# A change to a kernel

A Trainium2 kernel in raw Bass. Each change is traced through the code before it is run; then its result is given, and at the end why.

## The inputs

From the reference program:

~~~python
D_MODEL = 1024
BATCH = 1
SEQ = 1024
DEPTH = 1
D_MIX = 2 * D_MODEL
D_SSM = D_MIX // 2
SSM_HEAD_DIM = 64
SSM_HEADS = D_SSM // SSM_HEAD_DIM
SSM_GROUPS = 2
SSM_HEADS_PER_GROUP = SSM_HEADS // SSM_GROUPS
D_STATE = 128
D_CONV = 5
CHUNK = 128
D_XBC = D_SSM + 2 * SSM_GROUPS * D_STATE
D_ATTN = D_MIX - D_SSM
ATTN_HEADS = 8
ATTN_HEAD_DIM = D_ATTN // ATTN_HEADS // 2
ATTN_V_DIM = 2 * ATTN_HEAD_DIM
Q_BLOCK = 128
D_IN_PROJ = D_SSM + D_XBC + 2 * SSM_HEADS + 4 * D_ATTN
ALPHA = (2.0 * DEPTH) ** 0.25
BETA = (8.0 * DEPTH) ** -0.25
LN_EPS = 1e-5
RMS_EPS = 1e-5
_first_inputs = first_inputs
_narrow_inputs = first_inputs
CHUNK_2 = 64
D_MIX_2 = D_MODEL
HEAD_DIM = 64
GROUP_W = D_MIX_2 // 4
A_GROUPS = GROUP_W // HEAD_DIM
A_BLOCK = 128
B_HEADS = GROUP_W // HEAD_DIM
B_PREV_CHUNKS = 8
B_BAND = (B_PREV_CHUNKS + 1) * CHUNK_2
REL_CLIP = 128
C_HEADS = GROUP_W // HEAD_DIM
IDX_HEADS = 8
IDX_DIM = 64
TOPK_MAX = 256
T5_BUCKETS = 32
T5_MAX_DIST = 128
N_MEM = 256
def setup_inputs(seed=0):
    out = dict(first_inputs(seed))
    for name, value in second_inputs(seed + 1).items():
        if name != "x":
            out[name + "_2"] = value
    for name, value in third_inputs(seed + 2).items():
        if name != "x":
            out[name + "_3"] = value
    return out
def setup_inputs(seed=0):
    import zlib
    import numpy as np
    out = dict(_drawn_inputs(seed))
    spreads = {}
    factors = {'sinks_3': 2.82, 'norm_mlp_g_3': 2.714}
    for name, (base, spread) in spreads.items():
        noise = np.random.default_rng([zlib.crc32(name.encode()), seed]).standard_normal(out[name].shape)
        drawn = base * np.exp(spread * noise) if base else spread * noise
        out[name] = __import__('jax').numpy.asarray(drawn.astype(out[name].dtype))
    for name, factor in factors.items():
        out[name] = (out[name] * factor).astype(out[name].dtype)
    return out
~~~

## The kernel

This version passes the check below. Parts that the changes do not touch are left out, as marked.

~~~python
import math
from contextlib import ExitStack
import concourse.bass as bass
from concourse import mybir
P = 128
D = 1024
S = 1024
ST = S // P
KT = D // P
F32 = mybir.dt.float32
F32R = mybir.dt.float32r
ALU = mybir.AluOpType
# ... lines 13 to 58 left out
TAKEN_OVER = {
# ... lines 60 to 66 left out
    "wn_sc": ("conv_silu", 12), "wn_shift": ("conv_turned", 10), "wn_exp": ("conv_out", 10), "wn_turned": ("sc_tri", 16),
    "wn_copied": ("sc_exp", 16), "wn_av": ("sc_M", 16), "wn_y": ("sc_y", 16), "wn_ms": ("sc_yadd", 16), "wn_root": ("sc_yn", 8),
    "wn_z": ("sc_ms", 8), "wn_den": ("sc_rms", 8), "wn_sink": ("qk_hi", 32), "wn_sunk": ("qk_lo", 32),
# ... lines 70 to 76 left out
    def at(self, name, n):
        return self[name], n + (TAKEN_OVER[name][1] if name in TAKEN_OVER else 0)
# ... lines 79 to 85 left out
    def __init__(self, S, name, lanes, order=()):
        self.sems, self.values, self.n = [S[f"{name}{i}"] for i in range(lanes)], [0] * lanes, 0
        self.order = list(order)
        self.at = {x: (self.sems[i % lanes], 16 * (i // lanes + 1)) for i, x in enumerate(self.order)}
# ... lines 90 to 97 left out
        self.at[name] = (self.sems[lane], self.values[lane])
# ... lines 99 to 102 left out
        self.nc, self.prefix, self.at, self.end = nc, prefix, start, end
# ... lines 104 to 130 left out
def natural(pe, out, xT, st, w, c0, n, more=()):
# ... lines 132 to 157 left out
def norm_scale(K, v, s, out, src, g, b):
    K.vs.mark(v.reciprocal(s[:, 14:15], s[:, 14:15]))
    K.vs.mark(v.scalar_tensor_tensor(out, src, s[:, 12:13], g, ALU.subtract, ALU.mult))
# ... lines 161 to 166 left out
def square_scale(K, v, s, out, src, g):
    K.vs.mark(v.reciprocal(s[:, 1:2], s[:, 1:2]))
# ... lines 169 to 179 left out
    sp, S, L, dr, m = K.sp, K.S, K.loads, K.dr, K.p1
# ... lines 181 to 195 left out
    for st in range(1, 5):
# ... lines 197 to 211 left out
    a, S, m = K.a, K.S, K.p1
# ... lines 213 to 216 left out
def split_lo(K, item):
    v, S, m = K.v, K.S, K.p1
    v.wait_ge(S["nw_hi"], item + 1)
    v.tensor_tensor(m.wlo[item % 4], m.stage[item % 2], m.whi[item % 4], ALU.subtract).then_inc(S["nw_lo"], 1)
def dve_norm(K):
    v, S, m = K.v, K.S, K.p1
# ... lines 223 to 225 left out
    def front(st):
        v.wait_ge(*K.loads[("x", st)])
        norm_stats(K, v, K.stat[st], m.x[st % 3]).then_inc(S["ln_var"], 1)
    def turned_lo(st):
        v.wait_ge(S["ln_hi"], st + 1)
        cols = slice(st * P, (st + 1) * P)
        v.tensor_tensor(K.hTlo[:, :, cols], by_k(K.pair[3]), K.hThi[:, :, cols], ALU.subtract).then_inc(S["ln_lo"], 1)
# ... lines 233 to 240 left out
    def normed(st):
# ... lines 242 to 247 left out
        s, h = K.stat[st], m.h[st % 3]
        K.vs.mark(v.scalar_tensor_tensor(h, m.x[st % 3], s[:, 12:13], m.ln_g, ALU.subtract, ALU.mult))
# ... lines 250 to 258 left out
    for st in range(1, ST):
# ... lines 260 to 266 left out
        w, st = n // ST, n % ST
        if st in (2, 4) and w + 1 < len(NAT) and 2 * (w + 1) + (st == 4) >= 4:
# ... lines 269 to 272 left out
    a, S, m = K.a, K.S, K.p1
# ... lines 274 to 280 left out
    for st in range(ST):
# ... lines 282 to 285 left out
        if st in (4, 5):
# ... lines 287 to 290 left out
        w, st = n // ST, n % ST
# ... lines 292 to 297 left out
    pe, S, m = K.pe, K.S, K.p1
    pe.wait_ge(*K.loads["eye"])
    def job(n, part):
        w, st = n // ST, n % ST
# ... lines 302 to 331 left out
def pool_norm(K):
    g, S, m = K.g, K.S, K.p1
# ... lines 334 to 340 left out
    for st in range(ST):
        g.wait_ge(S["ln_var"], st + 1)
        s = K.stat[st][:, 14:15]
# ... lines 344 to 356 left out
    for st in range(ST - 3, ST):
# ... lines 358 to 379 left out
def dve_item(K, n):
# ... lines 381 to 383 left out
    K.v.tensor_tensor(K.it_lo[n % 2], K.it_stage[n % 2], K.it_hi[n % 2], ALU.subtract).then_inc(K.S["it_lo"], 1)
# ... lines 385 to 395 left out
    sp, S, L, dr, m = K.sp, K.S, K.loads, K.dr, K.p2
# ... lines 397 to 414 left out
    pe, S, m = K.pe, K.S, K.p2
# ... lines 416 to 458 left out
def act_conv(K):
    a, S, m = K.a, K.S, K.p2
# ... lines 461 to 469 left out
    for r in range(14):
# ... lines 471 to 498 left out
        if r == 2:
# ... lines 500 to 502 left out
            a.activation(u, u, ACT.Exp, scale=-1.0).then_inc(S["dt_u"], 1)
            a.wait_ge(*K.loads["A_log0"])
            a.wait_ge(*K.loads["A_log1"])
            a.activation(K.A32, K.A32, ACT.Exp).then_inc(S["A_exp"], 1)
        if r == 8:
            a.wait_ge(S["cum_sub"], 1)
            a.activation(K.carry, K.bank[7][:, 0:256].rearrange("p (s n) -> p s n", s=ST), ACT.Exp).then_inc(S["steps"], 1)
            a.activation(K.to_end, K.to_end, ACT.Exp).then_inc(S["steps"], 1)
            a.activation(K.from_start, K.cum, ACT.Exp).then_inc(S["steps"], 1)
def dve_conv(K):
    v, S, vs, m = K.v, K.S, K.vs, K.p2
    def then(instruction):
        vs.mark(instruction)
        v.wait_ge(vs.sem, vs.n)
# ... lines 517 to 526 left out
    def time_steps():
        v.wait_ge(S["dt_u"], 1)
        then(v.tensor_scalar(z, u, 2.0, None, ALU.add))
        then(v.reciprocal(z, z))
        then(v.tensor_tensor(z, z, u, ALU.mult))
        then(v.tensor_tensor(z2, z, z, ALU.mult))
        then(v.tensor_scalar(dt, z2, 1.0 / 19, 1.0 / 17, ALU.mult, ALU.add))
        for n in range(15, 0, -2):
            then(v.tensor_tensor(dt, dt, z2, ALU.mult))
            then(v.tensor_scalar(dt, dt, 1.0 / n, None, ALU.add))
            if n in (13, 7, 3):
                yield
        then(v.tensor_tensor(dt, dt, z, ALU.mult))
        then(v.tensor_scalar(V, V, 0.0, None, ALU.max))
        then(v.scalar_tensor_tensor(dt, dt, 2.0, V, ALU.mult, ALU.add))
        v.wait_ge(S["A_exp"], 1)
        then(v.tensor_scalar(K.A32, K.A32, -1.0, None, ALU.mult))
# ... lines 544 to 547 left out
    for r in range(12):
        tile = CONV_TILES[r]
        if r == 8:
            v.wait_ge(S["cum_mm"], 1)
            sums = K.bank[6][:, 0:256].rearrange("p (d s h) -> p s d h", d=2, s=ST)
            then(v.tensor_copy(K.cum.rearrange("p s (d h) -> p s d h", d=2), sums))
            v.tensor_tensor(K.to_end, K.bank[7][:, 0:256].rearrange("p (s n) -> p s n", s=ST), K.cum, ALU.subtract).then_inc(S["cum_sub"], 1)
# ... lines 555 to 561 left out
        for j in range(TAPS):
            tap = K.convw[:, tile, j:j + 1]
            if j == 0:
                then(v.tensor_scalar(acc, raw[:, 0:S_LEN], tap, None, ALU.mult))
            elif j < TAPS - 1:
                then(v.scalar_tensor_tensor(acc, raw[:, j:j + S_LEN], tap, acc, ALU.mult, ALU.add))
# ... lines 568 to 584 left out
    g, S, m = K.g, K.S, K.p2
# ... lines 586 to 603 left out
        at = []
# ... lines 605 to 613 left out
    pe, S = K.pe, K.S
# ... lines 615 to 626 left out
    a, S, qk = K.a, K.S, K.p3.qk
# ... lines 628 to 636 left out
def dve_quarters(K, ks):
    v, S = K.v, K.S
    for k in ks:
        x = k // 2
        if k % 2:
# ... lines 642 to 645 left out
            if k // 4 % 2 == 0:
                v.scalar_tensor_tensor(lo, K.bank[x % 2], HD ** -0.5, hi, ALU.mult, ALU.subtract).then_inc(S["qk_lo"], 1)
            else:
                v.tensor_tensor(lo, K.bank[x % 2], hi, ALU.subtract).then_inc(S["qk_lo"], 1)
# ... lines 650 to 652 left out
    sp, S, L, m = K.sp, K.S, K.loads, K.p3
# ... lines 654 to 701 left out
    pe, S, m = K.pe, K.S, K.p3
# ... lines 703 to 708 left out
    pe, S, m = K.pe, K.S, K.p3
# ... lines 710 to 794 left out
def act_scan(K):
    a, S, m = K.a, K.S, K.p3
# ... lines 797 to 805 left out
    def exps(c, gr):
# ... lines 807 to 810 left out
        a.activation(m.E.rearrange("p h l -> p (h l)"), K.pair[1], ACT.Exp).then_inc(S["sc_exp"], 1)
    def diagonal(c):
        a.wait_ge(S["sc_rms"], c + 1)
        for gr in range(GROUPS):
            last = a.activation(m.diag[gr], K.eye, ACT.Copy, scale=K.stat[c][:, 2 + gr:3 + gr])
# ... lines 816 to 824 left out
    a.activation(K.lam[:, 0:2], K.lam[:, 0:2], ACT.Exp).then_inc(S["lam_exp"], 1)
# ... lines 826 to 850 left out
def pool_scan(K):
    g, S, m = K.g, K.S, K.p3
# ... lines 853 to 889 left out
    for c in range(ST + 1):
        if c < ST - 1:
            scaled(ST + c)
        if c:
            s = K.stat[c - 1][:, 2:4]
# ... lines 895 to 904 left out
    v, S, lq = K.v, K.S, K.p4.lq
# ... lines 906 to 909 left out
def lambda_sum(K):
    v, lam = K.v, K.lam
    v.wait_ge(K.S["lam_exp"], 1)
    K.vs.mark(v.tensor_tensor(lam[:, 2:3], lam[:, 1:2], lam[:, 0:1], ALU.subtract))
    v.wait_ge(K.vs.sem, K.vs.n)
    K.vs.mark(v.tensor_scalar(lam[:, 2:3], lam[:, 2:3], -LAM_INIT, None, ALU.add))
def dve_scan(K):
    v, S, vs, m = K.v, K.S, K.vs, K.p3
    conv_over(K, v)
    def then(instruction):
        vs.mark(instruction)
        v.wait_ge(vs.sem, vs.n)
# ... lines 922 to 926 left out
    def faded(use, ch, d):
        v.wait_ge(S["sc_m"], K.misc_order.index(use) + 1)
        then(v.tensor_tensor(flat(m.state), flat(m.state), per_head(K.carry, ch, d), ALU.mult))
# ... lines 930 to 958 left out
    def gated(c):
        y, s = m.y[c % 2], K.stat[c]
        v.wait_ge(S["sc_yadd"], 2 * c + 2)
        v.wait_ge(*K.loads[("zg", c)])
        then(v.tensor_tensor(y, y, m.zg, ALU.mult))
# ... lines 964 to 969 left out
    vs.mark(v.tensor_tensor(K.below, K.lower, K.eye, ALU.subtract))
    vs.mark(v.tensor_tensor(K.above, K.upper, K.eye, ALU.subtract))
    v.wait_ge(S["dtA_hi"], 1)
    v.wait_ge(vs.sem, vs.n)
    v.tensor_tensor(K.dtA_lo, K.dtA, K.dtA_hi, ALU.subtract).then_inc(S["dtA_lo"], 1)
# ... lines 975 to 997 left out
    for c in range(ST + 1):
# ... lines 999 to 1011 left out
        if c < ST:
# ... lines 1013 to 1017 left out
            if c:
                v.wait_ge(S["sc_misc"], K.misc_order.index(("off", c)) + 1)
                then(v.tensor_tensor(m.y[c % 2], m.y[c % 2], m.yb, ALU.add))
# ... lines 1021 to 1033 left out
    S = K.S
# ... lines 1035 to 1044 left out
    sp, S, L, dr, m = K.sp, K.S, K.loads, K.dr, K.p4
# ... lines 1046 to 1078 left out
    pe, S, m = K.pe, K.S, K.p4
# ... lines 1080 to 1131 left out
def act_att(K):
    a, S, m = K.a, K.S, K.p4
    for r in range(UNITS + 6):
        u = r - 4
        if 0 <= u < UNITS:
# ... lines 1137 to 1139 left out
            a.activation(m.junk, K.bank[u % 2][:, 0:P], ACT.Square, accum_out=K.stat[u % 12][:, 7:8]).then_inc(S["att_sq"], 1)
# ... lines 1141 to 1146 left out
        for i, mp in enumerate((m.map0[r % 3], m.map1[r % 2])):
            if r < UNITS:
                s = K.stat[r % 12]
                a.wait_ge(S["att_shift"], 2 * r + i + 1)
                a.activation(mp, mp, ACT.Exp, bias=s[:, i:i + 1], scale=-1.0, accum_out=s[:, 2 + i:3 + i]).then_inc(S["att_exp"], 1)
# ... lines 1152 to 1160 left out
def dve_att(K):
    v, S, vs, m = K.v, K.S, K.vs, K.p4
    def then(instruction):
        vs.mark(instruction)
        v.wait_ge(vs.sem, vs.n)
    for r in range(UNITS + 6):
        if r < UNITS:
            h, t = r // ST, r % ST
            if t == 0:
# ... lines 1170 to 1173 left out
                then(v.tensor_scalar(m.dist, m.dist, 0.5 if h else -0.5, None, ALU.mult))
            x0 = S_LEN - P - t * P
            s = K.stat[r % 12]
# ... lines 1177 to 1184 left out
        if 0 <= u < UNITS:
            s = K.stat[u % 12]
# ... lines 1187 to 1189 left out
        if 0 <= u < UNITS:
            s, m0, m1 = K.stat[u % 12], m.map0[u % 3], m.map1[u % 2]
            v.wait_ge(S["att_exp"], 2 * u + 2)
            vs.mark(v.reciprocal(s[:, 4:5], s[:, 3:4]))
            then(v.tensor_scalar(s[:, 6:7], s[:, 2:3], s[:, 2:3], LN_EPS, ALU.mult, ALU.mult))
            then(v.scalar_tensor_tensor(s[:, 5:6], s[:, 4:5], s[:, 2:3], K.lam[:, 2:3], ALU.mult, ALU.mult))
            v.scalar_tensor_tensor(m0, m1, s[:, 5:6], m0, ALU.mult, ALU.add).then_inc(S["att_mix"], 1)
        u = r - 4
        if 0 <= u < UNITS:
# ... lines 1199 to 1206 left out
            v.scalar_tensor_tensor(m.out[u % 2], K.bank[u % 2][:, 0:P], K.stat[u % 12][:, 8:9], gate_place(K, h)[:, t], ALU.mult, ALU.mult).then_inc(S["att_y"], 1)
        if 0 <= r - GROUP_ROUND - 2 < 6:
            dve_group_step(K, *divmod(r - GROUP_ROUND - 2, 3))
def pool_att(K):
    g, S, m = K.g, K.S, K.p4
    for u in range(UNITS + 1):
        if u < UNITS:
            s = K.stat[u % 12][:, 8:9]
# ... lines 1215 to 1224 left out
    S = K.S
# ... lines 1226 to 1232 left out
    sp, S, L, m = K.sp, K.S, K.loads, K.p5
# ... lines 1234 to 1241 left out
        for st in range(4 * sh, 4 * sh + 4):
# ... lines 1243 to 1249 left out
    a, S, m = K.a, K.S, K.p5
# ... lines 1251 to 1273 left out
def dve_group_step(K, g, step):
    v, S, m = K.v, K.S, K.p5
    if step == 2:
        v.wait_ge(S["og_hi"], 2 * g + 2)
        v.tensor_tensor(m.ylo[g % 2], m.ystage[g % 2], m.yhi[g % 2], ALU.subtract).then_inc(S["og_lo"], 1)
# ... lines 1279 to 1285 left out
    if g % 8 < 4:
        last = v.scalar_tensor_tensor(out, src, K.gssm[:, i:i + 1], hi, ALU.mult, ALU.subtract)
    else:
        last = v.tensor_tensor(out, src, hi, ALU.subtract)
# ... lines 1290 to 1292 left out
    sp, S, L, m = K.sp, K.S, K.loads, K.p5
# ... lines 1294 to 1304 left out
    for st in range(4, ST):
# ... lines 1306 to 1312 left out
    pe, S, m = K.pe, K.S, K.p5
# ... lines 1314 to 1328 left out
    pe, S, m = K.pe, K.S, K.p5
# ... lines 1330 to 1370 left out
    a, S, m = K.a, K.S, K.p5
# ... lines 1372 to 1391 left out
def pool_out1(K):
    g, S, m = K.g, K.S, K.p5
    att_over(K, g)
    for st in range(ST):
        for i in range(2):
            g.wait_ge(S[("pj_var", "pj_var2")[i]], st + 1)
            s = K.stat[(2 * st + i) % 12][:, 14:15]
# ... lines 1399 to 1401 left out
def dve_out1(K):
    v, S, vs, m = K.v, K.S, K.vs, K.p5
# ... lines 1404 to 1408 left out
    def first(st):
        r, s = m.r[st % 4], K.stat[(2 * st) % 12]
# ... lines 1411 to 1415 left out
        vs.mark(v.scalar_tensor_tensor(r, r, s[:, 12:13], m.g, ALU.subtract, ALU.mult))
# ... lines 1417 to 1419 left out
    def second(st):
        r, s, h2 = m.r[st % 4], K.stat[(2 * st + 1) % 12], m.h2[st % 4]
# ... lines 1422 to 1426 left out
        vs.mark(v.scalar_tensor_tensor(h2, r, s[:, 12:13], m.g2, ALU.subtract, ALU.mult))
# ... lines 1428 to 1430 left out
    def low(st):
        cols = slice(st * P, (st + 1) * P)
        v.wait_ge(S["pj_hT"], st + 1)
        v.tensor_tensor(K.h2lo[:, :, cols], by_k(turn_pair(K, st)), K.h2hi[:, :, cols], ALU.subtract).then_inc(S["pj_hlo"], 1)
# ... lines 1435 to 1441 left out
        for norm, st in NORMS1.get(g, ()):
# ... lines 1443 to 1480 left out
    for st in range(4, ST):
# ... lines 1482 to 1491 left out
    a, S, o = K.a, K.S, K.project["b2p"]
# ... lines 1493 to 1503 left out
def dve_part_y(K, q, out):
    v, S = K.v, K.S
    src, hi, lo = part_y(K, q, out)
    v.wait_ge(*S.at("py_hi", 2 * q + out + 1))
    v.tensor_tensor(lo, src, hi, ALU.subtract).then_inc(S["py_lo"], 1)
def act_part_w(K, c):
    a, S, o = K.a, K.S, K.project["b2p"]
# ... lines 1511 to 1515 left out
def dve_part_w(K, c):
    v, S, o = K.v, K.S, K.project["b2p"]
    ks = slice(K_ORDER[2 * c], K_ORDER[2 * c] + 2)
    for half in range(2):
        v.wait_ge(*S.at("pw_hi", 2 * (c - VECTOR_W) + half + 1))
        v.tensor_tensor(o.wlo[half][:, ks], o.w[half][:, ks], o.whi[half][:, ks], ALU.subtract).then_inc(S["pw_lo"], 1)
def dve_both_w(K, c):
    v, S, vs, o = K.v, K.S, K.vs, K.project["b2p"]
# ... lines 1524 to 1529 left out
    for half in range(2):
        v.wait_ge(vs.sem, vs.n - 1 + half)
        v.tensor_tensor(o.wlo[half][:, ks], o.w[half][:, ks], o.whi[half][:, ks], ALU.subtract).then_inc(S["pw_lo"], 1)
# ... lines 1533 to 1541 left out
    sp, S, L, o = K.sp, K.S, K.loads, K.project[p]
# ... lines 1543 to 1548 left out
    for st in range(ST):
# ... lines 1550 to 1556 left out
    pe, S, o = K.pe, K.S, K.project[p]
# ... lines 1558 to 1582 left out
        st = r - 2
# ... lines 1584 to 1594 left out
def dve_project(K, p):
    v, S, vs, o = K.v, K.S, K.vs, K.project[p]
# ... lines 1597 to 1599 left out
    for r in range(ST + 1):
# ... lines 1601 to 1603 left out
        st = r - 1
        if st >= 0:
            x, s = o.r[st % 3], K.stat[(2 * st) % 12]
# ... lines 1607 to 1613 left out
            h2, s = o.h2[st % 2], K.stat[(2 * st + 1) % 12]
# ... lines 1615 to 1642 left out
def act_project(K, p):
    a, S, o = K.a, K.S, K.project[p]
# ... lines 1645 to 1647 left out
    for r in range(ST + 2):
# ... lines 1649 to 1651 left out
        st = r - 2
# ... lines 1653 to 1655 left out
        st = r - 1
        if 0 <= st < ST:
            a.wait_ge(S["pj_var"], o.n0 + st + 1)
            root(a, K.stat[(2 * st) % 12][:, 14:15]).then_inc(S["pj_std"], 1)
            a.wait_ge(S["pj_var2"], o.n0 + st + 1)
            s = K.stat[(2 * st + 1) % 12]
            root(a, s[:, 14:15] if o.b2 is not None else s[:, 1:2]).then_inc(S["pj_std2"], 1)
def pool_project(K, p):
    g, S, o = K.g, K.S, K.project[p]
    for st in range(ST):
# ... lines 1666 to 1672 left out
    for st in range(4, ST):
# ... lines 1674 to 1684 left out
    sp, S, L, dr, m = K.sp, K.S, K.loads, K.dr, K.p1
# ... lines 1686 to 1691 left out
    pe, S = K.pe, K.S
# ... lines 1693 to 1701 left out
    a, S = K.a, K.S
# ... lines 1703 to 1706 left out
    sp, S, L = K.sp, K.S, K.loads
# ... lines 1708 to 1716 left out
    sp, S, L, m = K.sp, K.S, K.loads, K.p2
# ... lines 1718 to 1720 left out
    pe, S, m = K.pe, K.S, K.p2
# ... lines 1722 to 1736 left out
    a, S, m = K.a, K.S, K.p2
# ... lines 1738 to 1743 left out
def dve_memory(K):
    v, S, m = K.v, K.S, K.p2
    v.wait_ge(S["mem_hi"], 1)
    v.tensor_tensor(m.mk[1], K.bank[6], m.mk[0], ALU.subtract).then_inc(S["mem_lo"], 1)
def sp_memory_out(K):
    sp, S, L, m = K.sp, K.S, K.loads, K.p2
# ... lines 1750 to 1788 left out
        for at, event in list(due):
# ... lines 1790 to 1854 left out
def dve_item2(K, n):
# ... lines 1856 to 1860 left out
    v.tensor_tensor(lo, K.t2.stage[:, :, 0:m], hi, ALU.subtract).then_inc(K.S["w2_lo"], 1)
def pool_item2(K, n):
# ... lines 1863 to 1866 left out
    g.tensor_tensor(lo, m.stage[:, :, 0:w], hi, ALU.subtract).then_inc(K.S["w2_lo"], 1)
# ... lines 1868 to 1873 left out
    at, out = 0, {}
# ... lines 1875 to 1883 left out
    pe, S, m = K.pe, K.S, K.t2
# ... lines 1885 to 1904 left out
    a, S = K.a, K.S
# ... lines 1906 to 1921 left out
    a.activation(row2(K, n, 0, kind in PARTED)[0:w, ss], bank[0:w], func, bias=bias, scale=scale).then_inc(S["p1_act"], 1)
    for item in SPLIT_AFTER.get(x, ()):
        act_item2(K, item)
def dve_half(K, x):
    v, S = K.v, K.S
# ... lines 1927 to 1932 left out
    v.scalar_tensor_tensor(row2(K, n, 1, True)[0:w, ss], K.bank[x % 2][0:w], K.bcol[0:w, n:n + 1], row2(K, n, 0, True)[0:w, ss], ALU.add, ALU.subtract).then_inc(S["p1_dve"], 1)
def pool_low(K, n):
    g, S = K.g, K.S
    i = LOW_BY_POOL.index(n)
    g.wait_ge(S["p1_act"], HALF_AT[(n, 1)] + 1)
    g.tensor_tensor(row2(K, n, 1, True), row2(K, n, 1, False), row2(K, n, 0, True), ALU.subtract).then_inc(S["row_lo"], 1)
    g.wait_ge(S["row_lo"], i + 1)
def quarter_behind_levels():
    at = PLAN2.index(LEVELS2[-1])
# ... lines 1942 to 1945 left out
    sp, S, L, dr, m = K.sp, K.S, K.loads, K.dr, K.t2
# ... lines 1947 to 1968 left out
    pe, S, m = K.pe, K.S, K.t2
# ... lines 1970 to 2014 left out
    a, S, m = K.a, K.S, K.t2
# ... lines 2016 to 2047 left out
def sgu_norm(K):
    v, S, vs, m = K.v, K.S, K.vs, K.t2
    v.wait_ge(S["p1_read"], misc2(K, ("t", "v", 1)) + 1)
    for st in range(ST):
# ... lines 2052 to 2061 left out
    for st in range(ST):
        vs.mark(v.scalar_tensor_tensor(m.vn[:, st], m.vn[:, st], m.stats[:, st, 6:7], m.g, ALU.subtract, ALU.mult))
# ... lines 2064 to 2069 left out
        self.K, self.at, self.held, self.turn = K, {}, {}, 0
# ... lines 2071 to 2075 left out
        self.at[i] = self.K.vs.n
# ... lines 2077 to 2095 left out
        K = self.K
# ... lines 2097 to 2110 left out
        K = self.K
# ... lines 2112 to 2127 left out
        K = self.K
# ... lines 2129 to 2135 left out
        K = self.K
        v, S = K.v, K.S
# ... lines 2138 to 2148 left out
        K = self.K
        v, S = K.v, K.S
# ... lines 2151 to 2162 left out
        K = self.K
        v, S, vs = K.v, K.S, K.vs
# ... lines 2165 to 2201 left out
        K = self.K
        v, S, k, x = K.v, K.S, K.kth[i], K.sel[t]
# ... lines 2204 to 2235 left out
    v, S, vs, m = K.v, K.S, K.vs, K.t2
# ... lines 2237 to 2294 left out
    g, S, m = K.g, K.S, K.t2
# ... lines 2296 to 2310 left out
    g, S, m = K.g, K.S, K.t2
# ... lines 2312 to 2360 left out
def attention_queries(K, A, heads=range(4)):
# ... lines 2362 to 2367 left out
def attention_keys(K, A, heads=range(4)):
# ... lines 2369 to 2401 left out
    sp, S, L = K.sp, K.S, K.loads
# ... lines 2403 to 2421 left out
def row_sums(K, T):
    return K.stat[T % 12][:, 4:8]
def row_ones(K, T):
    return K.stat[T % 12][:, 8:12]
def pe_attend(K):
    pe, S, C = K.pe, K.S, K.attend
# ... lines 2428 to 2478 left out
def act_attend(K):
    a, S, C = K.a, K.S, K.attend
    for r in range(ALL_UNITS + 3):
# ... lines 2482 to 2489 left out
        if u < ALL_UNITS:
            a.wait_ge(S["at_shift"], u + 1)
            e, s = C.maps[u % 4][:, 0:C.widths[u]], K.stat[u % 12]
            a.activation(e, e, ACT.Exp, bias=s[:, 0:1], scale=-1.0, accum_out=row_sums(K, u // 4)[:, u % 4:u % 4 + 1]).then_inc(S["at_exp"], 1)
        if r == ALL_UNITS:
            act_part_y(K, 0, False)
def dve_attend(K, top):
    v, S, vs, C = K.v, K.S, K.vs, K.attend
# ... lines 2498 to 2503 left out
    for r in range(ALL_UNITS + 7):
# ... lines 2505 to 2516 left out
        if u < ALL_UNITS:
            A, h, t = stage_of(K, u)
            width = C.widths[u]
            e, s = C.maps[u % 4][:, 0:width], K.stat[u % 12]
# ... lines 2521 to 2560 left out
    g, S, C = K.g, K.S, K.attend
# ... lines 2562 to 2589 left out
    at, before, out = 0, {}, []
# ... lines 2591 to 2604 left out
NH, NKV, W2 = 8, 2, 512
# ... lines 2606 to 2608 left out
    v, S, vs, m = K.v, K.S, K.vs, K.m3
# ... lines 2610 to 2628 left out
def sp_gate(K):
    sp, S, L, dr, m = K.sp, K.S, K.loads, K.dr, K.m3
# ... lines 2631 to 2636 left out
    for h in range(10):
        L.start(sp, ("gqk", h), m.gqk[:, h], rows(dr["q_norm_g_3" if h < NH else "k_norm_g_3"][0]))
    L.start(sp, "sinks", m.neg_sink, rows(dr["sinks_3"][0]))
# ... lines 2640 to 2652 left out
    pe, S, m = K.pe, K.S, K.m3
# ... lines 2654 to 2673 left out
    a, S, m = K.a, K.S, K.m3
# ... lines 2675 to 2688 left out
def pool_gate(K):
    g, S, m = K.g, K.S, K.m3
# ... lines 2691 to 2693 left out
    for h in range(NH):
# ... lines 2695 to 2699 left out
def dve_gate(K, taps):
    v, S, vs, m = K.v, K.S, K.vs, K.m3
# ... lines 2702 to 2717 left out
    v.tensor_scalar(m.gqk[:, 0:NH], m.gqk[:, 0:NH], HD ** -0.5, None, ALU.mult).then_inc(S["g3_small"], 1)
    v.wait_ge(*K.loads["sinks"])
    v.tensor_scalar(m.neg_sink, m.neg_sink, -1.0, None, ALU.mult).then_inc(S["g3_small"], 1)
    v.wait_ge(*K.loads["win"])
    for h in range(NH):
        v.wait_ge(*K.stores[("win_in", h)])
    v.tensor_tensor(m.bias, m.bias, over(m.win, 1, NH), ALU.add).then_inc(S["g3_small"], 1)
def pe_qkv3(K):
    pe, S, m = K.pe, K.S, K.m3
# ... lines 2727 to 2729 left out
        st = r - 2
# ... lines 2731 to 2746 left out
def act_qkv3(K):
    a, S, m = K.a, K.S, K.m3
    a.wait_ge(S["q3_edge"], 2)
    for r in range(ST + 2):
        st = r - 2
# ... lines 2752 to 2758 left out
        if r < ST:
            pair, s = K.pair[r % 2], K.stat[r]
# ... lines 2761 to 2770 left out
def dve_qkv3(K, taps):
    v, S, vs, m = K.v, K.S, K.vs, K.m3
    def then(instruction):
        vs.mark(instruction)
        v.wait_ge(vs.sem, vs.n)
    v.wait_ge(S["g3_small"], 1)
    for st in range(ST):
        raw, sq, s = m.raw[st % 2], m.sq[st % 3], K.stat[st]
        v.wait_ge(S["q3_sq"], st + 1)
        then(v.tensor_reduce(s[:, 0:10], by_head(sq), mybir.AxisListType.X, ALU.add))
        v.tensor_scalar(s[:, 0:10], s[:, 0:10], RMS3_EPS, None, ALU.add).then_inc(S["q3_ms"], 1)
        v.wait_ge(S["q3_root"], st + 1)
        then(v.reciprocal(s[:, 0:10], s[:, 0:10]))
        v.wait_ge(S["q3_raw"], st + 1)
        then(v.tensor_tensor(by_head(raw), by_head(raw), over(s[:, 0:10], 2, HD), ALU.mult))
        vs.mark(v.tensor_tensor(sq[:, 0:512].rearrange("p (i a e) -> p a i e", a=NKV, e=HD), raw[:, 0:512].rearrange("p (a i e) -> p a i e", a=NKV, e=HD),
                                m.gqk[:, 0:NH].rearrange("p (a i) e -> p a i e", a=NKV), ALU.mult))
        v.tensor_tensor(by_head(sq[:, 512:640]), by_head(raw)[:, NH:10], m.gqk[:, NH:10], ALU.mult).then_inc(S["q3_scaled"], 1)
        some(taps, (6, 6, 6, 6, 6, 5, 3, 0)[st])
def window(u):
    st = u // NH
    n = 2 if st else 1
    return u % NH, st, n, st + 1 - n
def turn_number(u):
    return u + ((u - 5) // 8 if u >= 5 else 0)
def mix_number(st):
    return min(8 * st + 13, ST * NH) + st
# ... lines 2798 to 2802 left out
    pe, S, m, n = K.pe, K.S, K.m3, mix_number(st)
# ... lines 2804 to 2806 left out
def pe_window(K):
    pe, S, m = K.pe, K.S, K.m3
    N = ST * NH
    pe.wait_ge(S["q3_out"], ST)
    for r in range(N + 5):
        u = r - 9
        if u >= 0 and u % NH == NH - 1:
            pe_mix(K, u // NH)
        i = norm3_tile(r, 0)
        if i is not None:
            if i == 0:
                pe.wait_ge(S["taps"], 4)
            else:
                pe.wait_ge(*S.at("n3_copied", i))
            transposed(pe, K.bank[3], [m.acc[k][:, i * P:(i + 1) * P] for k in range(4)], K.eye).then_inc(S["n3_turned"], 1)
        u = r - 5
        if 0 <= u < N:
            h, st, n, t0 = window(u)
            if h == 0 and st >= 2:
                pe.wait_ge(*S.at("wn_y", st - 1))
            pe.wait_ge(*S.at("wn_copied", turn_number(u) + 1))
            products(pe, K.bank[4 + st % 2][:, h * HD:(h + 1) * HD],
                     [(m.turned[u % 4][:, k], m.vv[:, t0 + k, (h // 4) * HD:(h // 4 + 1) * HD]) for k in range(n)]).then_inc(S["wn_av"], 1)
        u = r - 3
        if 0 <= u < N:
            h, st, n, t0 = window(u)
            bank = turn_number(u)
            if bank >= 2:
                pe.wait_ge(*S.at("wn_copied", bank - 1))
            pe.wait_ge(*S.at("wn_exp", u + 1))
            transposed(pe, K.bank[6 + bank % 2], [m.maps[u % 4][:, k * P:(k + 1) * P] for k in range(n)], K.eye).then_inc(S["wn_turned"], 1)
        u = r
        if u < N:
            h, st, n, t0 = window(u)
            if u >= 3:
                pe.wait_ge(*S.at("wn_shift", u - 2))
            pe.matmul(K.bank[u % 3][:, 0:n * P], m.qT[:, h % 4, h // 4, st * P:(st + 1) * P], m.kT[:, t0 * P:(st + 1) * P], start=True, stop=True).then_inc(S["wn_sc"], 1)
def act_mix(K, st):
    a, S, m, n = K.a, K.S, K.m3, mix_number(st)
    a.wait_ge(*S.at("wn_turned", n + 1))
    a.activation(m.mixT[:, 0:HV, st * P:(st + 1) * P], by_k(K.bank[6 + n % 2]), ACT.Copy).then_inc(S["wn_copied"], 1)
def out_weights(K, r, engine):
    c, rest = divmod(r, 7)
    if rest or not 0 <= c < 8:
        return None
    if c % 4 == 0:
        engine.wait_ge(*K.loads[f"w_out3_{c // 4}"])
    return c, c // 4, slice(c % 4 * 2, c % 4 * 2 + 2)
def act_out_weights(K, r):
    place = out_weights(K, r, K.a)
    if place:
        c, half, ks = place
        if c == 0:
            K.a.wait_ge(K.S["q3_mm"], ST)
        K.a.activation(K.m4.whi[half][:, ks], K.slot[1 + half][:, ks], ACT.Copy).then_inc(K.S["o3_whi"], 1)
def dve_out_weights(K, r):
    place = out_weights(K, r, K.v)
    if place:
        c, half, ks = place
        K.v.wait_ge(*K.S.at("o3_whi", c + 1))
        K.v.tensor_tensor(K.m4.wlo[half][:, ks], K.slot[1 + half][:, ks], K.m4.whi[half][:, ks], ALU.subtract).then_inc(K.S["o3_wlo"], 1)
def act_parts(K, st):
    m, mixT = K.m4, K.m3.mixT
    K.a.activation(m.mhi[st % 2][:, 0:HV], mixT[:, 0:HV, st * P:(st + 1) * P], ACT.Copy).then_inc(K.S["n3_mix"], 1)
def mix_lo(K, st):
    return K.m4.lo[:, :, st * P:(st + 1) * P] if st else K.m4.lo0
def dve_parts(K, st):
    m, mixT = K.m4, K.m3.mixT
    K.v.wait_ge(*K.S.at("n3_mix", 2 * st + 1))
    K.v.tensor_tensor(mix_lo(K, st)[:, 0:HV], mixT[:, 0:HV, st * P:(st + 1) * P], m.mhi[st % 2][:, 0:HV], ALU.subtract).then_inc(K.S["n3_mlo"], 1)
def act_window(K):
    a, S, m = K.a, K.S, K.m3
    N = ST * NH
    for r in range(N + 3):
        u = r - 9
        if u >= 0 and u % NH == NH - 1:
            act_mix(K, u // NH)
        u = r - 3
        if 0 <= u < N:
            n = turn_number(u)
            if u >= 4:
                a.wait_ge(*S.at("wn_av", u - 3))
            a.wait_ge(*S.at("wn_turned", n + 1))
            w = window(u)[2]
            a.activation(m.turned[u % 4][:, 0:w], by_k(K.bank[6 + n % 2][:, 0:w * P]), ACT.Copy).then_inc(S["wn_copied"], 1)
        u = r
        if u < N:
            h, st, n, _ = window(u)
# ... lines 2895 to 2903 stand in the diff
            a.activation(K.m3n.y[:, i], K.bank[3], ACT.Copy).then_inc(S["n3_copied"], 1)
        act_out_weights(K, r - 3)
        if r == NORM3 + 41:
            a.wait_ge(*S.at("n3_y", ST))
            act_parts(K, 0)
def power(K, x):
    return K.g.tensor_tensor(x, x, K.half.to_broadcast([P, x.shape[1]]), ALU.pow)
def pool_window(K):
    g, S = K.g, K.S
    for r in range(ST * NH):
        u = r - 6
        if u >= 0 and u % NH == NH - 1:
            st = u // NH
            g.wait_ge(*S.at("wn_ms", st + 1))
            power(K, K.stat[(2 * st + 1) % 12][:, 1:2]).then_inc(S["wn_root"], 1)
        i = norm3_tile(r, 3)
        if i is not None:
            g.wait_ge(*S.at("n3_ms", i + 1))
            power(K, K.m3n.rs0[:, i:i + 1]).then_inc(S["n3_root"], 1)
def window_scaled(K, st):
    v, S, m = K.v, K.S, K.m3
    y, z = m.ys[(2 * st) % 3], m.ys[(2 * st + 1) % 3]
    v.wait_ge(*S.at("wn_root", st + 1))
    v.scalar_tensor_tensor(z, y, K.stat[(2 * st + 1) % 12][:, 1:2], m.ga, ALU.mult, ALU.mult).then_inc(S["wn_z"], 1)
def window_row(K, st):
    v, S, m = K.v, K.S, K.m3
    s, s2, y, z = K.stat[(2 * st) % 12], K.stat[(2 * st + 1) % 12], m.ys[(2 * st) % 3], m.ys[(2 * st + 1) % 3]
    v.wait_ge(*S.at("wn_av", NH * (st + 1)))
    if st >= 2:
        v.wait_ge(*S.at("wn_turned", mix_number(st - 2) + 1))
    v.wait_ge(*S.at("wn_den", st + 1))
    v.tensor_tensor(by_head(y), by_head(K.bank[4 + st % 2]), over(s[:, 0:NH], 2, HD), ALU.mult).then_inc(S["wn_y"], 1)
    v.wait_ge(*S.at("wn_y", st + 1))
    square_stats(K, v, s2, z, y, RMS3_EPS).then_inc(S["wn_ms"], 1)
def dve_window(K, taps):
    v, S, vs, m, c = K.v, K.S, K.vs, K.m3, K.m3n
    N = ST * NH
    def then(instruction):
        vs.mark(instruction)
# ... lines 2943 to 2949 stand in the diff
        u = r
        if u < N:
            h, st, n, _ = window(u)
            s = K.stat[(2 * st) % 12]
            v.wait_ge(*S.at("wn_sc", u + 1))
            if u >= 4:
# ... lines 2956 to 2967 stand in the diff
        some(taps, 1)
        dve_out_weights(K, r - 4)
        i = norm3_tile(r, 2)
        if i is not None:
            v.wait_ge(*S.at("n3_copied", i + 1))
            then(v.bn_stats(c.stats[:, i], c.y[:, i]))
            then(v.bn_aggr(c.mv[:, i], c.stats[:, i]))
            v.tensor_scalar(c.rs0[:, i:i + 1], c.mv[:, i, 1:2], RMS3_EPS, None, ALU.add).then_inc(S["n3_ms"], 1)
        i = norm3_tile(r, 3)
        if i is not None:
            if i == 0:
                for name in ("conv_ln_g_3", "conv_ln_b_3"):
                    v.wait_ge(*K.loads[name])
            v.wait_ge(*S.at("n3_root", i + 1))
            then(v.scalar_tensor_tensor(c.y[:, i], c.y[:, i], c.mv[:, i, 0:1], c.gl, ALU.subtract, ALU.mult))
            v.scalar_tensor_tensor(c.y[:, i], c.y[:, i], c.rs0[:, i:i + 1], c.bl, ALU.mult, ALU.add).then_inc(S["n3_y"], 1)
        if r == NORM3 + 42:
            v.wait_ge(*S.at("n3_turned", ST))
            dve_parts(K, 0)
def sp_out3(K):
    sp, S, L, n, m = K.sp, K.S, K.loads, K.m3n, K.m4
    sp.wait_ge(S["taps"], 4)
    L.start(sp, "conv_ln_g_3", n.gl, rows(K.dr["conv_ln_g_3"][0]))
    L.start(sp, "conv_ln_b_3", n.bl, rows(K.dr["conv_ln_b_3"][0]))
    sp.wait_ge(*S.at("n3_turned", ST))
    L.start(sp, "conv_out_g_3", n.gout, rows(K.dr["conv_out_g_3"][0]))
    L.start(sp, "gm", m.gm, rows(K.dr["norm_mlp_g_3"][0]))
    sp.wait_ge(*S.at("wn_copied", ST * NH + ST))
    for st in range(ST):
        L.start(sp, ("x3", st), m.x3[:, st], K.x3_dram[st * P:(st + 1) * P, :])
    sp.wait_ge(*S.at("n3_z", ST))
    L.start(sp, ("mlp", 0), item_tiles(mlp_place(K, 0)[0], 0), item_source(K, 0))
    sp.wait_ge(*S.at("o3_mm", ST))
    L.start(sp, ("mlp", 1), item_tiles(mlp_place(K, 1)[0], 1), item_source(K, 1))
def pe_out3(K):
    pe, S, n, m = K.pe, K.S, K.m3n, K.m4
    def turned(st):
        if st < 2:
            pe.wait_ge(*S.at("wn_copied", ST * NH + ST - 1 + st))
        else:
            pe.wait_ge(*S.at("n3_mlo", 2 * (st - 2) + 2))
        pe.wait_ge(*S.at("n3_z", st + 1))
        transposed(pe, K.bank[6 + st % 2], [n.z[st % 3][:, k * P:(k + 1) * P] for k in range(HV)], K.eye).then_inc(S["n3_turned"], 1)
    def part(r, conv):
        hi, lo, first = m.mhi[r % 2], mix_lo(K, r), HV if conv else 0
        pe.wait_ge(*S.at("n3_mlo", 2 * r + conv + 1))
        for half in range(2):
            for k in range(first, first + HV):
                for i, (x, w) in enumerate(((hi, m.whi), (hi, m.wlo), (lo, m.whi))):
                    last = pe.matmul(K.pair[r % 2][:, half * 512:(half + 1) * 512], x[:, k], w[half][:, k], start=k + i == 0, stop=k + i == KT + 1)
        return last
    pe.wait_ge(*S.at("o3_wlo", 8))
    part(0, 0)
    turned(0)
    pe_mix(K, ST - 1)
    for r in range(ST):
        if r >= 2:
            pe.wait_ge(*S.at("o3_x", r - 1))
        elif r == 1:
            pe.wait_ge(*S.at("n3_copied", ST))
        if r:
            part(r, 0)
        part(r, 1).then_inc(S["o3_mm"], 1)
        if r + 1 < ST:
            turned(r + 1)
        if r:
            row_turned(K, r - 1)
def row_turned(K, st):
    pe, S, m = K.pe, K.S, K.m4
    if st:
        pe.wait_ge(*S.at("o3_lo", st))
    pe.wait_ge(*S.at("o3_h", st + 1))
    transposed(pe, K.pair[2], [m.h[st % 2][:, k * P:(k + 1) * P] for k in range(KT)], K.eye).then_inc(S["o3_turned"], 1)
def act_out3(K):
    a, S, n, m = K.a, K.S, K.m3n, K.m4
    def silu(st):
        a.wait_ge(*S.at("n3_y", st + 1))
        a.activation(n.y[:, st], n.y[:, st], ACT.Silu).then_inc(S["n3_silu"], 1)
    def mixed(st):
        a.wait_ge(*S.at("n3_turned", ST + st + 1))
        a.activation(m.mhi[st % 2][:, HV:KT], by_k(K.bank[6 + st % 2]), ACT.Copy).then_inc(S["n3_mix"], 1)
    for st in range(3):
# ... lines 3050 to 3052 left out
    for st in range(3, ST):
# ... lines 3054 to 3062 left out
        st = r - 1
# ... lines 3064 to 3066 left out
def pool_out3(K):
    g, S, n = K.g, K.S, K.m3n
    for st in range(3):
        g.wait_ge(*S.at("n3_ms", ST + st + 1))
        power(K, n.rs[:, st:st + 1]).then_inc(S["n3_root"], 1)
        if st == 0:
            g.wait_ge(*S.at("wn_ms", ST))
            power(K, K.stat[(2 * ST - 1) % 12][:, 1:2]).then_inc(S["wn_root"], 1)
    for r in range(ST):
# ... lines 3076 to 3079 left out
        power(K, K.stat[r][:, 1:2]).then_inc(S["o3_root"], 1)
def dve_out3(K):
    v, S, vs, n, m = K.v, K.S, K.vs, K.m3n, K.m4
    def then(instruction):
        vs.mark(instruction)
        v.wait_ge(vs.sem, vs.n)
    def squares(st):
# ... lines 3087 to 3091 left out
        then(v.tensor_tensor_reduce(n.z[st % 3], n.y[:, st], n.y[:, st], 1.0 / W2, 0.0, ALU.mult, ALU.add, n.rs[:, st:st + 1]))
        v.tensor_scalar(n.rs[:, st:st + 1], n.rs[:, st:st + 1], RMS3_EPS, None, ALU.add).then_inc(S["n3_ms"], 1)
    def mixed(st):
# ... lines 3095 to 3097 left out
        v.tensor_tensor(mix_lo(K, st)[:, HV:KT], by_k(K.bank[6 + st % 2]), m.mhi[st % 2][:, HV:KT], ALU.subtract).then_inc(S["n3_mlo"], 1)
# ... lines 3099 to 3114 left out
    for r in range(ST + 1):
# ... lines 3116 to 3124 left out
        st = r
        if st < ST:
            h, s = m.h[st % 2], K.stat[st]
# ... lines 3128 to 3135 left out
        st = r - 1
        if st >= 0:
            v.wait_ge(*S.at("o3_hi", st + 1))
            cols = slice(st * P, (st + 1) * P)
            v.tensor_tensor(m.lo[:, :, cols], by_k(K.pair[2]), m.hi[:, :, cols], ALU.subtract).then_inc(S["o3_lo"], 1)
# ... lines 3141 to 3166 left out
    sp, S, L, m = K.sp, K.S, K.loads, K.m5
# ... lines 3168 to 3174 left out
    pe, S, m = K.pe, K.S, K.m5
# ... lines 3176 to 3211 left out
def weights_split(K, n, hi, lo):
    e, S = (K.a if hi else K.v), K.S
# ... lines 3214 to 3224 left out
    if lo:
        e.wait_ge(*S.at("ml_whi", n + 1))
        e.tensor_tensor(low, stage, high, ALU.subtract).then_inc(S["ml_wlo"], 1)
def act_mlp(K):
    a, S, m = K.a, K.S, K.m5
# ... lines 3230 to 3247 left out
def dve_mlp(K):
    v, S, m = K.v, K.S, K.m5
    v.wait_ge(*S.at("o3_lo", ST))
    for n, (kind, fb) in enumerate(ITEMS):
        if kind == "up":
            for f in range(FB):
# ... lines 3254 to 3258 left out
                v.tensor_tensor(m.act[fb % 3][1][:, f], tmp, m.act[fb % 3][0][:, f], ALU.subtract).then_inc(S["ml_alo"], 1)
# ... lines 3260 to 3271 left out
    for st in range(ST):
        K.g.wait_ge(*K.S.at("ml_acc", ST * (BLOCKS - 1) + st + 1))
        K.stores.start(K.g, ("out", st), K.out[0, st * P:(st + 1) * P, :], K.m4.x3[:, st])
    for st in range(ST):
# ... lines 3276 to 3281 left out
    K.h_dram, K.xs_dram, K.yb_dram = dram("h_spill", (S_LEN, D)), dram("x_spill", (ST, P, D)), dram("y_backward", (ST, P, D))
    K.nat_dram = {w: dram(f"{w}_spill", (ST, P, D)) for w in "zvg"}
    K.qk_dram, K.yT_dram = dram("qk_spill", (2 * A_HEADS, 2, P, S_LEN)), dram("yT_spill", (2 * KT, P, S_LEN))
    top = Space(nc, "b1", K.slots0, TOP)
    K.hThi, K.hTlo = top.take("hThi", [P, KT, S_LEN], F32R), top.take("hTlo", [P, KT, S_LEN], F32R)
    narrow0 = top.at
    a, m = Space(nc, "b1ln", narrow0, TOP), Part()
    K.p1 = m
# ... lines 3290 to 3297 left out
    K.row_dram = {name: dram(f"{name}_row", (n, length)) for name, n, length in ROW_KINDS}
    K.wide_dram = {name: dram(f"{name}_wide", (n, P, length)) for name, n, length in ROW_KINDS}
# ... lines 3300 to 3446 left out
def block_three_memory(nc, K):
# ... lines 3448 to 3459 left out
    m.neg_sink, m.bias, m.ga = a.take("sink", [P, NH]), a.take("bias", [P, NH, WIN]), a.take("ga", [P, W2])
# ... lines 3461 to 3465 left out
    m.hot, m.tab = a.take("hot", [32, WIN_LEN]), a.take("tab", [32, NH])
    K.win_dram = [nc.dram_tensor(f"win{h}", (P, WIN_LEN), F32).ap() for h in range(NH)]
# ... lines 3468 to 3500 left out
def store_order():
# ... lines 3502 to 3509 left out
    for h in range(NH):
# ... lines 3511 to 3581 left out
def program(nc, dram, out):
    with ExitStack() as ctx:
# ... lines 3584 to 3595 left out
        K.half, K.minus, K.stat, K.lam = fixed.take("half", [P, 1]), fixed.take("minus", [P, 1]), fixed.several("stat", 12, [P, 24]), fixed.take("lam", [P, 4])
# ... lines 3597 to 3636 left out
~~~

## The check

Each version is built for the chip and then run in the instruction-level simulator with its race detector on. The run must end, and the outputs must be finite and agree with the reference within bounds. A version can fail by a data race, a semaphore race, a deadlock, NaN or inf, wrong values, a read of memory that it has not written, or a refusal by the build. The simulator fills memory that was never written with NaN and refuses most reads of bytes that still belong to an earlier tile.

## Change 1, to the kernel above

~~~diff
--- before.py
+++ after.py
@@ -2895,9 +2895,11 @@
             s, e = K.stat[(2 * st) % 12], m.maps[u % 4][:, 0:n * P]
             a.wait_ge(*S.at("wn_shift", u + 1))
             a.activation(e, e, ACT.Exp, bias=s[:, h:h + 1], scale=-1.0, accum_out=s[:, 8 + h:9 + h]).then_inc(S["wn_exp"], 1)
-            if h == NH - 1:
-                a.wait_ge(*S.at("wn_sink", st + 1))
-                a.activation(s[:, 0:NH], s[:, 0:NH], ACT.Exp).then_inc(S["wn_sunk"], 1)
+        u = r - 1
+        if 0 <= u < N and u % NH == NH - 1:
+            s = K.stat[2 * (u // NH) % 12]
+            a.wait_ge(*S.at("wn_sink", u // NH + 1))
+            a.activation(s[:, 0:NH], s[:, 0:NH], ACT.Exp).then_inc(S["wn_sunk"], 1)
         i = norm3_tile(r, 1)
         if i is not None:
             a.wait_ge(*S.at("n3_turned", i + 1))
@@ -2943,7 +2945,7 @@
         v.wait_ge(vs.sem, vs.n)
     v.wait_ge(S["g3_small"], 3)
     v.wait_ge(*K.loads["attn_g"])
-    for r in range(N + 1):
+    for r in range(N + 2):
         u = r - 6
         if u >= 0 and u % NH == NH - 1:
             window_row(K, u // NH)
@@ -2956,12 +2958,17 @@
                 v.wait_ge(*S.at("wn_turned", turn_number(u - 4) + 1))
             v.tensor_tensor_reduce(m.maps[u % 4][:, 0:n * P], K.bank[u % 3][:, 0:n * P], m.bias[:, h, WIN - n * P:WIN], -1.0, m.neg_sink[:, h:h + 1],
                                    ALU.add, ALU.min, s[:, h:h + 1]).then_inc(S["wn_shift"], 1)
-            if h == NH - 1:
-                v.wait_ge(*S.at("wn_exp", u + 1))
-                v.tensor_tensor(s[:, 0:NH], s[:, 0:NH], m.neg_sink, ALU.subtract).then_inc(S["wn_sink"], 1)
-                v.wait_ge(*S.at("wn_sunk", st + 1))
-                then(v.tensor_tensor(s[:, 0:NH], s[:, 0:NH], s[:, 8:16], ALU.add))
-                v.reciprocal(s[:, 0:NH], s[:, 0:NH]).then_inc(S["wn_den"], 1)
+        u = r - 1
+        if 0 <= u < N and u % NH == NH - 1:
+            s = K.stat[2 * (u // NH) % 12]
+            v.wait_ge(*S.at("wn_exp", u + 1))
+            v.tensor_tensor(s[:, 0:NH], s[:, 0:NH], m.neg_sink, ALU.subtract).then_inc(S["wn_sink"], 1)
+        u = r - 2
+        if 0 <= u < N and u % NH == NH - 1:
+            s = K.stat[2 * (u // NH) % 12]
+            v.wait_ge(*S.at("wn_sunk", u // NH + 1))
+            then(v.tensor_tensor(s[:, 0:NH], s[:, 0:NH], s[:, 8:16], ALU.add))
+            v.reciprocal(s[:, 0:NH], s[:, 0:NH]).then_inc(S["wn_den"], 1)
         u = r - 6
         if u >= 0 and u % NH == NH - 1:
             window_scaled(K, u // NH)
~~~

### Trace

1. Hunks in order.
   - `act_window`: the sink `Exp` on `s[:, 0:NH]` (`wn_sunk`, waiting on `wn_sink`) moves out of round 8st+7 into round 8st+8, after the next unit's exp. `s` is now named through `u // NH`.
   - `dve_window` loop: 65 rounds become 66.
   - `dve_window` body: the sink subtract (waits `wn_exp`, increments `wn_sink`) moves to round 8st+8. The add and reciprocal (wait `wn_sunk`, increment `wn_den`) move to round 8st+9.
   - Buffers: `K.stat[(2*st)%12]` columns 0:16 and `m.neg_sink`. No bank or shape changes.

2. Indices. `2 * (u // NH) % 12` parses as `(2 * (u // NH)) % 12`, the old slot expression. For st = 0..7 the slots are 0, 2, 4, 6, 8, 10, 0, 2. With N = 64, the ACT sink units are u = 7, 15, ..., 63 at r = 8, 16, ..., 64. `range(N + 3)` ends at 66, so all eight run. The DVE subtract runs at r = 8..64 and den at r = 9..65. `range(N + 2)` ends at 65, so all eight of each run. The counts stay 8 for `wn_sink`, `wn_sunk` and `wn_den`.

3. First group, DVE. Round 7 issues shift 7 into `stat[0][:, 7:8]`, `wn_shift` 8. Round 8 issues shift 8 into `stat[2][:, 0:1]`, then waits `wn_exp` at `u + 1` = 8 and subtracts on `stat[0][:, 0:8]`. Could the subtract read a shift statistic not yet landed? The Trainium skill, on VectorE, warns that the drain does not make a same-engine read-after-write safe. Here ACT's exp for u = 7 waits `wn_shift` 8 and then increments `wn_exp` to 8, so waiting for 8 covers shifts 0..7. Shift 8, possibly in flight, is in another stat tile.

4. ACT, first group. Round 7: exp 7, `wn_exp` 8, accumulating into `stat[0][:, 15:16]`. Round 8: exp 8 waits `wn_shift` 9, writes `stat[2][:, 8:9]`, and then the sink exp waits `wn_sink` 1. Could the DVE subtract overwrite a bias column while an exp still reads it? The subtract requires `wn_exp` 8, the completion of exp 7; ACT is a strict FIFO and all eight exps have incremented the semaphore by then. Exp 8 reads `stat[2]`, untouched by the subtract.

5. Den at DVE round 9 waits `wn_sunk` 1, so columns 0:8 have landed. Columns 8:16 were already covered by the `wn_exp` 8 wait in round 8. The add goes through `then(...)`, which waits on `vs` before the reciprocal. Both instructions keep their form and operands, so legality does not change.

6. Does any reader of den come too early? `window_row` for st runs at r = 8st+13 and waits `wn_den` st+1; den is issued at 8st+9, earlier in DVE program order. For st = 6 these are rounds 57 and 61. For st = 7 the row would be round 69, beyond the loop both before and after; it belongs to the following functions, whose lines are partly left out, but den 8 is issued at round 65 inside this loop.

7. Deadlock at a middle group, st = 1.
   - DVE round 16: shift 16 waits `wn_sc` 17 and `wn_turned` for u = 12, which is PE round 15. The subtract waits `wn_exp` 16 from ACT round 15.
   - ACT round 16: `act_mix(0)` waits turn 13, the mix transpose PE issues at its round 16 after `wn_z` of DVE round 13. It then copies unit 13, runs exp 16 (needing shift 16, which precedes the subtract) and waits `wn_sink` 2.
   - DVE round 17: shift 17 needs `wn_sc` 18. PE round 17 transposes u = 14 with turn number 15, waiting `wn_copied` 14; that is the mix copy at the head of ACT round 16, before the moved wait. DVE then waits `wn_sunk` 2 from ACT round 16.
   
   Every dependence points to an earlier round or an earlier position of the same round. No cycle closes.

8. Last group. DVE round 64 has `u < N` false, so only the subtract waits `wn_exp` 64, which is ACT round 63. ACT round 64 does its copy for u = 61, skips the unit exp and issues `wn_sunk` 8. DVE round 65 finishes den. PE rounds 64..68 wait for exps and copies only, so none wait on den.

9. Removed waits. DVE round 8st+7 no longer waits for exp 8st+8. Did that wait protect `m.maps[u % 4]`? For u = 8 the shift overwrites slot 0, last used by u = 4; it waits `wn_turned` of `turn_number(4) + 1` = 5, and the PE transpose itself waited `wn_exp` 5. That closes both the exp's accesses and the transpose read. The score bank `u % 3` is guarded by PE's `wn_shift` u-2. ACT's lost wait on `wn_sink` in round 8st+7 guarded only the stat columns; `m.turned[u % 4]` keeps `wn_av` u-3.

10. Slot reuse. `stat[0]` returns at st = 6, u = 48, while group 0's last reader is `window_row(0)` at round 13, with its own `wn_y` wait before round 48. ACT's accumulation into columns 8:16 at u = 48 follows `wn_shift` 49, long after den 0's `vs` wait. Stat slots 1, 3, 5, 7, 9 and 11 of the row and Pool use are odd, so the later sink and den steps on the even slots do not meet them.

11. Extra DVE round 65. `window_row` and `window_scaled` test u = 59, 59 % 8 = 3: nothing. `dve_out_weights(K, 61)` gives divmod (8, 5): None. `some(taps, 1)` takes one more step of a generator not printed; PE's first `n3` tile already waits `taps` 4, so the taps must be finished well before. `norm3_tile` is not printed. ACT waits `n3_y` for all eight at round NORM3 + 41, and `dve_parts` at NORM3 + 42 must fall within the old loop because pe_out3 needs its first `n3_mlo`; the tiles are over before round 65.

12. Later reuse of memory. Does the subtract at round 64 read `m.neg_sink` after something overwrites it? The `x3` loads wait `wn_copied` 72, which includes mix 7, behind z 7 and den 8. The `gout` and `gm` loads wait only `n3_turned` 8, which ordered nothing against the sink read before either. Their addresses are left out; they cannot lie over `neg_sink` while shifts still read it. PE's score-bank reuse in `pe_out3` follows the u = 63 transpose, which waited `wn_exp` 64.

13. Semaphore offsets. `S.at` adds constants from `TAKEN_OVER`; the order and number of increments per name are unchanged, and each of the three has one incrementing engine. No wait can be met by a different increment.

14. Weighing. No fault was found. The riskiest access is the DVE subtract overwriting `stat[..][:, 0:8]` with exp 8st+8 in flight. It is closed by `v.wait_ge(*S.at("wn_exp", u + 1))` and by that exp using the next even slot. A small residue rests on the unprinted taps and tile helpers in round 65. The forecast is a pass.

Verdict before the run: it passes the check (chance of passing: 91 in 100).

### Result

The version passed the check.

## Why change 1 passed

A near version deadlocked:

~~~text
DeadlockException: Deadlock detected!
simulate(): machine quiescent with 41 timeline(s) still parked — deadlock:
  core 0 I-14705: parked on SemWait { wait: SyncWait { sync_type: semaphore, id: 154, ant_name: Some("conv_raw"), wait_mode: sem_ge_imm, wait_value: Some(13), wait_reg: None }, receive_overhead_ns: 29 }
  core 0 I-1739: parked on SemWait { wait: SyncWait { sync_type: semaphore, id: 153, ant_name: Some("sc_exp"), wait_mode: sem_ge_imm, wait_value: Some(88), wait_reg: None }, receive_overhead_ns: 0 }
[cut]
~~~

From that version to this one:

~~~diff
--- before.py
+++ after.py
@@ -2946,5 +2946,5 @@
     v.wait_ge(S["g3_small"], 3)
     v.wait_ge(*K.loads["attn_g"])
-    for r in range(N + 1):
+    for r in range(N + 2):
         u = r - 6
         if u >= 0 and u % NH == NH - 1:
~~~

The change moves the denominator step to `u = r - 2`. For the last unit, u = 63, it therefore runs in round 65, and the line that allows it is `for r in range(N + 2):`, whose last round is 65 with N = 64.

With `range(N + 1)` the last round is 64. The subtract for u = 63 still runs there, and ACT's `range(N + 3)` still gives the eighth `wn_sunk`. The eighth `wn_den`, however, is never issued. `window_row(K, 7)`, which would fall in round 69 and so after this loop, waits `wn_den` 8 for ever. No eighth `wn_ms`, root or `wn_z` follows, and the last mix copy cannot come.

The message fits. `wn_copied` is `("sc_exp", 16)`, so the parked wait on `sc_exp` at 88 is 72 + 16. That is likely `sp.wait_ge(*S.at("wn_copied", ST * NH + ST))`, starved of the last mix copy. The parked `conv_raw` wait cannot be mapped from the printed lines.

The rule comes from the code: each group's increment must be issued before a wait for its count can end. Elsewhere the moved waits look only to an earlier round or an earlier place in the same round, and the subtract stays behind `v.wait_ge(*S.at("wn_exp", u + 1))`.

On a chip. No chip run of this version is shown, and a pass in the simulator leaves that open.

The trace in hindsight. Steps 2 and 6 decided it: `range(N + 2)` ends at 65, and den 8 comes before the row that waits on it.

Step 8 is false in "PE rounds 64..68 wait for exps and copies only": round 64 has u = 55, so `pe_mix(K, 6)` runs there. By step 7's reading it waits on `wn_z`, hence on den 7, issued in round 57, so it is harmless.

Step 13 is false in "each of the three has one incrementing engine": `wn_sunk` is `qk_lo` from 32, which `dve_quarters` increments on DVE and ACT increments here. The offset keeps the counts apart.

Step 9 misnames the removed wait in "no longer waits for exp 8st+8": the count `wn_exp` 8st+8 is the exp of unit 8st+7. The argument that follows does not rest on this.

Step 11 guessed at `norm3_tile` and the taps, and step 12 at the load addresses. The pass settles these in the simulator only.

To carry over. When a step in a hand-pipelined loop is delayed by k rounds, recompute the round of its last unit on every engine and check each loop bound against it. Then find who waits for the last count after the loop.
